# A change to a kernel

A Trainium2 kernel in raw Bass. Each change is traced through the code before it is run; then its result is given, and at the end why.

## The inputs

From the reference program:

~~~python
D_MODEL = 1024
BATCH = 1
SEQ = 1024
DEPTH = 1
N_HEADS_A = 8
N_KV_HEADS_A = 2
HEAD_DIM_A = 64
GROUP_A = N_HEADS_A // N_KV_HEADS_A
N_IDX_HEADS = 4
IDX_DIM = 64
TOPK_MAX = 256
N_HEADS_B = 8
Q_LORA = 384
KV_LORA = 256
NOPE_DIM = 64
ROPE_DIM = 32
V_DIM_B = 64
ROPE_THETA = 10000.0
D_FF = 4 * D_MODEL
PLE_DIM = 256
Q_BLOCK = 128
EPS = 1e-6
IN_SIZES = (
    N_HEADS_A * HEAD_DIM_A,
    N_KV_HEADS_A * HEAD_DIM_A,
    N_KV_HEADS_A * HEAD_DIM_A,
    N_IDX_HEADS * IDX_DIM,
    IDX_DIM,
    N_IDX_HEADS,
    Q_LORA,
    KV_LORA,
    ROPE_DIM,
    D_MODEL,
    D_MODEL,
)
D_IN = sum(IN_SIZES)
kernel_name = "hybrid_dsa_mla_gated_block"
_drawn_inputs = setup_inputs
def setup_inputs(seed: int = 0) -> dict:
    key = jax.random.key(seed)
    ks = jax.random.split(key, 20)
    x = jax.random.normal(ks[0], (BATCH, SEQ, D_MODEL), jnp.float32)
    p = jax.random.normal(ks[1], (DEPTH, BATCH, SEQ, PLE_DIM), jnp.float32)
    offsets = jax.random.randint(ks[2], (BATCH, 1), 0, 4096, dtype=jnp.int32)
    positions = (jnp.arange(SEQ, dtype=jnp.int32)[None, :] + offsets).astype(jnp.int32)
    L = DEPTH
    return {
        "x": x,
        "p": p,
        "positions": positions,
        "g_mix": _gain(ks[3], (L, D_MODEL)),
        "w_in": _dense(ks[4], (L, D_MODEL, D_IN), D_MODEL),
        "g_cq": _gain(ks[5], (L, Q_LORA)),
        "w_uq": _dense(ks[6], (L, Q_LORA, N_HEADS_B * (NOPE_DIM + ROPE_DIM)), Q_LORA),
        "g_ckv": _gain(ks[7], (L, KV_LORA)),
        "w_ukv": _dense(ks[8], (L, KV_LORA, N_HEADS_B * (NOPE_DIM + V_DIM_B)), KV_LORA),
        "w_pa": _dense(ks[9], (L, N_HEADS_A * HEAD_DIM_A, D_MODEL), N_HEADS_A * HEAD_DIM_A),
        "w_pb": _dense(ks[10], (L, N_HEADS_B * V_DIM_B, D_MODEL), N_HEADS_B * V_DIM_B),
        "w_out": _dense(ks[11], (L, D_MODEL, D_MODEL), D_MODEL),
        "g_mlp": _gain(ks[12], (L, D_MODEL)),
        "w_ff1": _dense(ks[13], (L, D_MODEL, D_FF), D_MODEL),
        "w_ff2": _dense(ks[14], (L, D_FF, D_MODEL), D_FF),
        "g_ple": _gain(ks[15], (L, D_MODEL)),
        "w_ple_gate": _dense(ks[16], (L, D_MODEL, D_MODEL), D_MODEL),
        "w_ple": _dense(ks[17], (L, PLE_DIM, D_MODEL), PLE_DIM),
        "g_final": _gain(ks[18], (D_MODEL,)),
    }
def setup_inputs(seed=0):
    import zlib
    import numpy as np
    out = dict(_drawn_inputs(seed))
    spreads = {}
    factors = {'g_cq': 8.0, 'g_ckv': 8.0, 'g_mlp': 3.407, 'g_ple': 8.0, 'g_final': 2.895}
    for name, (base, spread) in spreads.items():
        noise = np.random.default_rng([zlib.crc32(name.encode()), seed]).standard_normal(out[name].shape)
        drawn = base * np.exp(spread * noise) if base else spread * noise
        out[name] = __import__('jax').numpy.asarray(drawn.astype(out[name].dtype))
    for name, factor in factors.items():
        out[name] = (out[name] * factor).astype(out[name].dtype)
    return out
~~~

## The kernel

This version passes the check below. Parts that the changes do not touch are left out, as marked.

~~~python
from contextlib import ExitStack
import concourse.bass as bass
from concourse import mybir
P = 128
F32 = mybir.dt.float32
F32R = mybir.dt.float32r
BF16 = mybir.dt.bfloat16
I32 = mybir.dt.int32
ALU = mybir.AluOpType
ACT = mybir.ActivationFunctionType
AXIS = mybir.AxisListType
HEADS, HEAD_DIM = 8, 64
KV_HEADS_A = 2
IDX_HEADS = 4
TOPK = 256
NOPE, ROPE = 64, 32
THETA = 10000.0
# ... lines 18 to 21 left out
SCALE_B = (NOPE + ROPE) ** -0.5
# ... lines 23 to 27 left out
KT, WCOL = 4, 256
class Place:
# ... lines 30 to 35 stand in the diff
        self.start = (self.slabs, self.groups, self.turns)
    def end(self, trips):
        now = (self.slabs, self.groups, self.turns)
        assert tuple(n - s for n, s in zip(now, self.start)) == self.per, (now, self.start, self.per)
        self.slabs, self.groups, self.turns = (n + p * (trips - 1) for n, p in zip(now, self.per))
# ... lines 41 to 50 stand in the diff
        self.slabs += slabs
        if turn or not slabs:
            self.turns += 1
            done = ("turn", self.value(self.turns, self.per[2]))
        else:
            done = ("slab", self.value(self.slabs, self.per[0]))
        return n % 2, done, self.value(n // 2, per // 2), self.value(n // 2 + 1, per // 2)
def build(nc, x, p, positions, g_mix, w_in, g_cq, w_uq, g_ckv, w_ukv, w_pa, w_pb, w_out, g_mlp, w_ff1, w_ff2,
          g_ple, w_ple_gate, w_ple, g_final, out):
    _, S, D = x.shape
    FF = w_ff1.shape[2]
    QL, KVL, PL = w_uq.shape[1], w_ukv.shape[1], w_ple.shape[1]
    TT = S // P
    DT = D // P
    QT, KVT = QL // P, KVL // P
    HALF = S // 2
    HD = HEADS * HEAD_DIM
# ... lines 68 to 71 left out
    KR0 = CQ0 + QL + KVL
    G0 = KR0 + ROPE
    QB_DIM = NOPE + ROPE
    assert (S, D) == (1024, 1024) and QT == 3 and KVT == 2
    GATES_N = 2 * D // (2 * WCOL)
# ... lines 77 to 79 left out
    KEYS = [(i + 1) * P for i in range(TT)]
    SC_AT = [sum(KEYS[:i]) for i in range(TT)]
    SELECT_FROM = TOPK // P
    x2, p2, out2 = x[0], p[0, 0], out[0]
# ... lines 84 to 90 stand in the diff
        base = (nc.sbuf_base + 31) // 32 * 32
        def at(name, off, shape, dt=F32):
            return nc.alloc_sbuf_tensor_at(name, [P] + shape, dt, offset=base + off)
        W_AT, NX, R1, R2, T = 0, 24 * K, 88 * K, 136 * K, 182 * K
        MISC = 198 * K
        w_raw = [at(f"w_raw{s}", W_AT + s * 4 * K, [KT, WCOL]) for s in range(2)]
# ... lines 97 to 103 stand in the diff
        x_tok = at("x_tok", R1, [TT, D])
# ... lines 105 to 108 left out
        ckv_hi, ckv_lo = at("ckv_hi", R1, [KVT, S], F32R), at("ckv_lo", R1 + 8 * K, [KVT, S], F32R)
# ... lines 110 to 116 stand in the diff
        sc = at("sc", R2, [sum(KEYS)])
# ... lines 118 to 129 left out
        rope_a = at("rope_a", T, [S])
# ... lines 131 to 144 stand in the diff
        pick = at("pick", NX + 59 * K, [HEADS])
# ... lines 146 to 155 left out
        ident = at("ident", m, [P])
        ones = at("ones", m + 512, [P])
# ... lines 158 to 165 stand in the diff
            at0 = names.setdefault(name, (sum(v[1] for v in names.values()), n))[0]
            assert at0 + n <= COLS
            return cols[:, at0:at0 + n]
        g_cq_c, g_ckv_c = col("g_cq", QT), col("g_ckv", KVT)
        g_mlp_c, g_ple_c = col("g_mlp", DT), col("g_ple", DT)
        eps_c = col("eps")
        q_scale = col("q_scale", YT)
        inv_c = col("inv", 2)
# ... lines 174 to 176 left out
        max_c = col("max", 4)
# ... lines 178 to 187 stand in the diff
        rows = at("rows", R1 + 38 * K, [2, P])
        ps = ctx.enter_context(nc.psum_tensor("ps", [P, 8, HALF], F32))
        def bank(b, n=1):
            return ps[:, b:b + n, :].rearrange("p b n -> p (b n)")
        def tile_ps(half, j, n=1):
            return bank(4 * half + 2 * j, 2 * n)
        def sem(name):
            return ctx.enter_context(nc.semaphore(name))
        raw_loaded = [sem("raw_loaded0"), sem("raw_loaded1")]
        hi_ready, lo_ready = sem("hi_ready"), sem("lo_ready")
        slab_used, turn_done = sem("slab_used"), sem("turn_done")
        psum_free = [sem("psum_free0"), sem("psum_free1")]
# ... lines 200 to 205 left out
        ones_again = sem("ones_again")
        row_ready = sem("row_ready")
# ... lines 208 to 214 left out
        inv_copied = sem("inv_copied")
# ... lines 216 to 235 left out
        c_sum = sem("c_sum")
# ... lines 237 to 246 stand in the diff
        turned = sem("turned")
        unit_dve = sem("unit_dve")
        unit_act = sem("unit_act")
# ... lines 250 to 255 stand in the diff
        yb_hi_done = sem("yb_hi_done")
# ... lines 257 to 279 left out
        def complete(eng, done):
            eng.wait_ge(turn_done if done[0] == "turn" else slab_used, done[1])
# ... lines 282 to 296 stand in the diff
        IDX_ORDER = list(range(IDX_HEADS))
        SLOPES = [2.0 ** (-8.0 * (hd + 1) / HEADS) for hd in range(HEADS)]
        LATENTS = [(cq[:, k, :], cq_lo[:, k, :], cq_hi[:, k, :], rms_c[:, 0, :], k == 0, max(k - 1, 0), g_cq_c[:, k:k + 1])
                   for k in range(QT)]
        LATENTS += [(ckv[:, k, :], ckv_lo[:, k, :], ckv_hi[:, k, :], rms_c[:, 1, :], k == 0, QT - 1, g_ckv_c[:, k:k + 1])
# ... lines 302 to 308 stand in the diff
        N = len(STEPS)
        NB = N // 2
        BANK_BLOCKS = HALF // P
        RING = 3
        S_BANK, PV_BANK = 4, 3
        UNITS = []
        UNIT_AT = {}
# ... lines 316 to 322 stand in the diff
            for e in range(2):
# ... lines 324 to 332 left out
        for half in range(2):
# ... lines 334 to 346 left out
        def prob_t_of(n, e):
            return (prob_tb if STEPS[n][0] == "B" else prob_ta)[2 * (n % 2) + e]
# ... lines 349 to 355 stand in the diff
            return 1 + max(n for n, (b, _, q) in enumerate(STEPS) if (b, q) == (br, p))
# ... lines 357 to 359 left out
        def _(sp):
            at_ = Place()
            def load(src, nk=KT, n=WCOL):
                s, first, num, _ = at_.slab()
                if first >= 2:
                    sp.wait_ge(lo_ready, num - 1)
                sp.dma_start(w_raw[s][:, 0:nk, 0:n], src).then_inc(raw_loaded[s], 16)
            def load_kn(w, c0, n=WCOL):
                for k0 in (0, KT):
                    load(wt(w, k0, KT, c0, n), KT, n)
# ... lines 370 to 383 left out
            sp.dma_start(ka[HEAD_DIM:P, 0, :], ka[0:HEAD_DIM, 0, :]).then_inc(ka_copied, 16)
            sp.dma_start(ka[0:HEAD_DIM, 1, :], ka[HEAD_DIM:P, 1, :]).then_inc(ka_copied, 16)
            load_kn(wi, CQ0 + WCOL)
            load_kn(wi, CQ0 + 2 * WCOL, P)
            with sp.Fori(0, GATES_N) as i:
                at_.loop(i, 4, 0)
# ... lines 390 to 433 stand in the diff
                                 gates_d[bass.ds(i * 2 + br * DT, 2)].rearrange("a q n -> q a n")
                                 ).then_inc(sig_loaded, 16)
            sp.wait_ge(gate_saved, 16 * 2 * DT)
            sp.wait_ge(pv_done, NB)
# ... lines 438 to 474 left out
        def _(pool):
# ... lines 476 to 489 left out
            def lo_parts(k):
                for _ in range(k):
                    s, _, num, _ = at_.slab()
                    pool.wait_ge(hi_ready, num + 1)
                    pool.tensor_tensor(w_lo[s][:, :, :], w_raw[s][:, :, :], w_hi[s][:, :, :].bitcast(F32),
                                       ALU.subtract).then_inc(lo_ready, 1)
# ... lines 496 to 524 left out
            def lo_loop(trips, n):
                with pool.Fori(0, trips) as i:
                    at_.loop(i, n, 0)
# ... lines 528 to 540 stand in the diff
        @block.scalar
        def _(act):
            at_ = Place()
            ahead = Place()
            steps = [0]
            def link(ins):
# ... lines 547 to 555 stand in the diff
                    act.activation(w_hi[s][:, :, :], w_raw[s][:, :, :], ACT.Copy).then_inc(hi_ready, 1)
            def group(slabs=0):
                half, done, _, free = at_.group(slabs)
                complete(act, done)
                return half
# ... lines 561 to 564 left out
            for t in range(TT):
# ... lines 566 to 571 left out
                if t == 0:
                    act.wait_ge(row_ready, 1)
                act.activation(rstd_c[:, t % 2:t % 2 + 1], ss_c[:, t % 2:t % 2 + 1], ACT.Sqrt,
                               bias=eps_c, scale=1.0 / D).then_inc(row_std, 1)
                if t >= 1:
# ... lines 577 to 583 stand in the diff
            act.wait_ge(rope_arg, 2)
            link(act.activation(stage[lo:hi, :], stage[lo:hi, :], ACT.Sin, scale=inv_c[lo:hi, 1:2]))
            act.dma_start(rope_d[1], stage[lo:hi, :]).then_inc(rope_saved, 16)
            hi_parts(2)
            half = group(2)
            act.activation(qi[:, :, :].rearrange("q a n -> q (a n)"), bank(4 * half, 4), ACT.Copy).then_inc(
# ... lines 590 to 651 left out
            hi_parts(2)
# ... lines 653 to 659 stand in the diff
                for j in range(2):
                    hi_parts(2)
                    half, done, _, free = at_.group(2)
                    complete(act, done)
                    for t in range(2):
# ... lines 665 to 669 left out
                        else:
                            gate.then_inc(psum_free[half], 1)
                            freed(act, half, free)
                        act.dma_start(gates_d[bass.ds(i * 4 + n, 1)].rearrange("a q n -> q (a n)"),
                                      stage[:, :]).then_inc(gate_saved, 16)
# ... lines 675 to 709 stand in the diff
            def copy_turned(n, e):
# ... lines 711 to 838 left out
        def _(dve):
            at_ = Place()
            steps = [0]
            def link(ins):
                steps[0] += 1
                ins.then_inc(dve_step, 1)
                dve.wait_ge(dve_step, steps[0])
            def group(slabs=0, turn=False):
                half, done, _, free = at_.group(slabs, turn)
                complete(dve, done)
                return half
            dve.memset(eps_c, EPS).then_inc(row_ready, 1)
# ... lines 851 to 859 stand in the diff
            def x_lo(t):
                half, _, _, _ = at_.group()
                dve.wait_ge(n_hi_done, t + 1)
                dve.tensor_tensor(n_lo[:, :, t * P:(t + 1) * P],
                                  bank(4 * half, 2).rearrange("q (k n) -> q k n", k=DT),
# ... lines 865 to 871 stand in the diff
                link(dve.reciprocal(r, r))
                dve.scalar_tensor_tensor(x_tok[:, t, :], x_tok[:, t, :], r, gmix_row[:, :], ALU.mult,
                                         ALU.mult).then_inc(x_scaled, 1)
# ... lines 875 to 882 left out
            def distances(i):
                d = sc[:, SC_AT[i]:SC_AT[i] + KEYS[i]]
                link(dve.tensor_scalar(d, pos_f[:, 0:KEYS[i]], neg_pos[:, i:i + 1], None, ALU.add))
# ... lines 886 to 892 stand in the diff
                link(dve.tensor_scalar(turns, ang, 0.15915494309189535, quarter, ALU.mult, ALU.add))
# ... lines 894 to 896 left out
                link(dve.scalar_tensor_tensor(arg, turns, -TWO_PI_2, arg, ALU.mult, ALU.add))
# ... lines 898 to 906 stand in the diff
            dve.wait_ge(wi_copied, 1)
# ... lines 908 to 939 left out
            for f, i in enumerate(FAR):
# ... lines 941 to 951 left out
# ... lines 952 to 985 stand in the diff
                    if UNITS[u][0] == "dve":
                        k0, k1 = tiles_of(i, half)
                        if n >= 2:
                            dve.wait_ge(pv_done, n - 1)
# ... lines 990 to 1007 left out
            for n in range(N + 1):
                for e in range(2):
# ... lines 1010 to 1020 left out
                    else:
                        if n >= NB + 2:
                            dve.wait_ge(turned, turned_after(n - 2, e))
                        if n == NB and e == 0:
                            dve.wait_ge(near_masked, SELECT_FROM)
                        link(dve.tensor_tensor_reduce(prob_of(n, e)[:, 0:w], s, sc[:, SC_AT[i]:SC_AT[i] + w], 1.0,
                                                      LOWEST, ALU.subtract, ALU.max, top))
                        dve.tensor_scalar(shift, top, -SLOPES[hd], None, ALU.mult).then_inc(shift_ready, 1)
                if n == N:
# ... lines 1030 to 1036 stand in the diff
                                         pick[0:2 * HEADS, :].unsqueeze(2).to_broadcast([2 * HEADS, HEADS, HEAD_DIM])))
# ... lines 1038 to 1151 left out
        def _(pe):
            at_ = Place()
            def group():
                half, _, before, _ = at_.group()
                freed(pe, half, before)
                return half
            def product(half, tiles, slabs, moving, open_=False, first_wait=None, after=None):
                total = sum(nk for nk in slabs)
                k = 0
                for nk in slabs:
                    s, _, num, _ = at_.slab()
                    pe.wait_ge(lo_ready, num + 1)
                    for kk in range(nk):
                        if first_wait:
                            first_wait(k)
                        xh, xl = moving(k)
                        for j, (c, w) in enumerate(tiles):
                            wh, wl = w_hi[s][:, kk, c:c + w], w_lo[s][:, kk, c:c + w]
                            for wm, xm, a, z in ((wh, xh, True, False), (wh, xl, False, False), (wl, xh, False, True)):
                                for t in range(2):
                                    last = pe.matmul(bank(4 * half + 2 * j + t)[0:w, :], wm,
                                                     xm[:, t * HALF:(t + 1) * HALF],
                                                     start=(k == 0 and a), stop=(k == total - 1 and z and not open_))
                        if after:
                            after(k)
                        k += 1
                    last.then_inc(slab_used, 1)
# ... lines 1179 to 1181 left out
            def project(tiles=FULL, wait=None, moving=normed):
                half = group()
                product(half, tiles, (KT, KT), moving, first_wait=wait)
# ... lines 1185 to 1191 stand in the diff
                half = group()
# ... lines 1193 to 1231 left out
                last = pe.transpose(bank(4 * half, 2)[:, t * P:(t + 1) * P], va_features[:, t * P:(t + 1) * P], ident[:, :])
# ... lines 1233 to 1243 stand in the diff
            for c in range(2):
                for t in range(2):
# ... lines 1246 to 1290 stand in the diff
                q = slice(i * P, (i + 1) * P)
                if n == NB:
                    pe.wait_ge(prob_ready, 2 * n)
# ... lines 1294 to 1444 left out
~~~

## The check

Each version is built for the chip and then run in the instruction-level simulator with its race detector on. The run must end, and the outputs must be finite and agree with the reference within bounds. A version can fail by a data race, a semaphore race, a deadlock, NaN or inf, wrong values, a read of memory that it has not written, or a refusal by the build. The simulator fills memory that was never written with NaN and refuses most reads of bytes that still belong to an earlier tile.

## Change 1, to the kernel above

~~~diff
--- before.py
+++ after.py
@@ -30,6 +30,7 @@
     def __init__(self):
         self.slabs = self.groups = self.turns = 0
         self.i, self.per = None, (0, 0, 0)
+        self.more = [0, 0]
     def loop(self, i, slabs=0, groups=0, turns=0):
         assert slabs % 2 == 0 and groups % 2 == 0
         self.i, self.per = i, (slabs, groups, turns)
@@ -41,10 +42,11 @@
         self.i, self.per = None, (0, 0, 0)
     def value(self, first, per):
         return first if self.i is None or per == 0 else self.i * per + first
-    def slab(self):
+    def slab(self, dmas=1):
         n, per = self.slabs, self.per[0]
         self.slabs += 1
-        return n % 2, n, self.value(n, per), self.value(16 * (n // 2 + 1), 8 * per)
+        self.more[n % 2] += dmas - 1
+        return n % 2, n, self.value(n, per), self.value(16 * (n // 2 + 1 + self.more[n % 2]), 8 * per)
     def group(self, slabs=0, turn=False):
         n, per = self.groups, self.per[1]
         self.groups += 1
@@ -84,7 +86,7 @@
     wi, uq, ukv, pa, pb, wo = w_in[0], w_uq[0], w_ukv[0], w_pa[0], w_pb[0], w_out[0]
     f1, f2, pg, pw = w_ff1[0], w_ff2[0], w_ple_gate[0], w_ple[0]
     gates_d = nc.dram_tensor("gates_scratch", (2 * D // P, P, S), F32, kind="Internal").ap()
-    rope_d = nc.dram_tensor("rope_scratch", (2, ROPE, S), F32, kind="Internal").ap()
+    rope_d = nc.dram_tensor("rope_scratch", (2, P, S), F32, kind="Internal").ap()
     ctx = ExitStack()
     with ctx:
         K = 1024
@@ -97,7 +99,9 @@
         w_hi = [at(f"w_hi{s}", W_AT + (8 + s * 4) * K, [KT, WCOL], F32R) for s in range(2)]
         w_lo = [at(f"w_lo{s}", W_AT + (16 + s * 4) * K, [KT, WCOL], F32R) for s in range(2)]
         n_hi, n_lo = at("n_hi", NX, [DT, S], F32R), at("n_lo", NX + 32 * K, [DT, S], F32R)
-        qb, kvb = at("qb", NX, [HEADS, S]), at("kvb", NX + 32 * K, [HEADS, S])
+        qn, kn = at("qn", NX, [HEADS // 2, S]), at("kn", NX + 16 * K, [HEADS // 2, S])
+        qr, qr_other = at("qr", NX + 32 * K, [2, S]), at("qr_other", NX + 40 * K, [2, S])
+        vb = at("vb", NX + 48 * K, [TT, HD])
         merged_hi = at("merged_hi", NX, [DT, S], F32R)
         n2_hi, n2_lo = at("n2_hi", NX + 32 * K, [DT, S], F32R), at("n2_lo", NX, [DT, S], F32R)
         ya_hi, ya_lo = at("ya_hi", NX + 32 * K, [YT, S], F32R), at("ya_lo", NX + 48 * K, [YT, S], F32R)
@@ -110,7 +114,6 @@
         ckv, cq = at("ckv", R1 + 8 * K, [KVT, S]), at("cq", R1 + 28 * K, [QT, S])
         cq_hi, cq_lo = at("cq_hi", R1 + 16 * K, [QT, S], F32R), at("cq_lo", R1 + 28 * K, [QT, S], F32R)
         rms_c = at("rms_c", R1 + 40 * K, [2, S])
-        vb = at("vb", R1, [TT, HD])
         yb_hi, yb_lo = at("yb_hi", R1 + 16 * K, [YT, S], F32R), at("yb_lo", R1 + 32 * K, [YT, S], F32R)
         yb = at("yb", R1 + 32 * K, [YT, S])
         h = at("h", R1, [DT, S])
@@ -131,14 +134,14 @@
         rope_k = at("rope_k", T + 4 * K, [S])
         rope_r = at("rope_r", T + 8 * K, [S])
         rope_cos, rope_sin = at("rope_cos", T + 4 * K, [S]), at("rope_sin", T + 8 * K, [S])
-        swap = [at("swap0", MISC + 4 * K, [S]), at("swap1", R1 + 40 * K, [S])]
-        kr = at("kr", T + 12 * K, [S])
+        rope_t = at("rope_t", T, [S])
+        perm = at("perm", T + 12 * K, [P])
+        kr = at("kr", MISC + 4 * K, [S])
         prob_b = [at(f"prob_b{e}", T + 4 * e * K, [S]) for e in range(2)]
         prob_a = [at(f"prob_a{j}", NX + 4 * j * K, [S]) for j in range(4)]
-        prob_tb = [at(f"prob_tb{j}", off, [S]) for j, off in enumerate((T + 8 * K, T + 12 * K, R1 + 28 * K, MISC + 4 * K))]
+        prob_tb = [at(f"prob_tb{j}", off, [S]) for j, off in enumerate((T + 8 * K, T + 12 * K, R1 + 28 * K, R1))]
         prob_ta = [at(f"prob_ta{j}", NX + (32 + 4 * j) * K, [S]) for j in range(4)]
         ya = at("ya", NX + 16 * K, [YT, S])
-        sums_a = at("sums_a", NX + 58 * K + 768, [TT, HEADS])
         spread = at("spread", NX + 56 * K, [YT, 2, HEAD_DIM], F32R)
         inv_f = at("inv_f", NX + 58 * K, [TT, HEADS])
         inv_hl = at("inv_hl", NX + 58 * K + 256, [TT, 2, HEADS], F32R)
@@ -158,8 +161,8 @@
         ident_b = at("ident_b", m + 1024, [P], BF16)
         causal_b = at("causal_b", m + 1280, [P], BF16)
         small = m + 1536
-        COLS = 64
-        assert base + small + 4 * (COLS + 24) <= nc.sbuf_usable_end
+        COLS = 72
+        assert base + small + 4 * (COLS + 14) <= nc.sbuf_usable_end
         cols = at("cols", small, [COLS])
         names = {}
         def col(name, n=1):
@@ -178,10 +181,11 @@
         shift_c = col("shift", 4)
         neg_pos = col("neg_pos", TT)
         q_norm = col("q_norm", TT)
+        kv_norm = col("kv_norm", TT)
+        count_c = col("count", TT - SELECT_FROM)
         bar_i = at("bar_i", small + 4 * COLS, [TT - TOPK // P], I32)
         bar_f = bar_i.bitcast(F32)
-        count_c = at("count", small + 4 * (COLS + 8), [TT - TOPK // P])
-        drop_i = at("drop", small + 4 * (COLS + 16), [TT - TOPK // P], I32)
+        drop_i = at("drop", small + 4 * (COLS + 8), [TT - TOPK // P], I32)
         w_tok = at("w_tok", R1 + 32 * K, [TT, IDX_HEADS])
         pos_i = at("pos_i", R1 + 33 * K, [S], I32)
         pos_ci = at("pos_ci", R1 + 37 * K, [TT], I32)
@@ -237,10 +241,12 @@
         gate_ready = sem("gate_ready")
         gate_saved = sem("gate_saved")
         table_loaded = sem("table_loaded")
-        swap_loaded = [sem("swap_loaded0"), sem("swap_loaded1")]
         rope_done = sem("rope_done")
-        q_norm_turned = sem("q_norm_turned")
-        kr_copied = sem("kr_copied")
+        qr_in = sem("qr_in")
+        kr_w_loaded = sem("kr_w_loaded")
+        kr_in = sem("kr_in")
+        perm_ready = sem("perm_ready")
+        qr_copied = sem("qr_copied")
         s_ready = sem("s_ready")
         shift_ready = sem("shift_ready")
         prob_ready = sem("prob_ready")
@@ -250,6 +256,7 @@
         pv_done = sem("pv_done")
         y_copied = sem("y_copied")
         norm_ready = sem("norm_ready")
+        kv_inverted = sem("kv_inverted")
         y_norm = sem("y_norm")
         y_hi_done = sem("y_hi_done")
         y_split = sem("y_split")
@@ -282,15 +289,16 @@
         def freed(eng, half, count):
             if not isinstance(count, int) or count > 0:
                 eng.wait_ge(psum_free[half], count)
+        def flat(slab):
+            return slab[:, :, :].rearrange("q k c -> q (k c)")
         def wt(w, k0, nk, c0, n):
             return w[k0 * P:(k0 + nk) * P, :].rearrange("(k q) c -> q k c", q=P)[:, :, bass.ds(c0, n)]
         VA_GROUP = TT + 6
-        SUM_GROUP = VA_GROUP + 3 + 2 * GATES_N
-        KR_GROUP = SUM_GROUP + 1
-        LATENT_HEADS = [(kind, g) for kind in ("q", "kv", "vt") for g in range(HEADS // 2)]
-        KV_GROUP, UQ_GROUP, VT_GROUP = ([KR_GROUP + 1 + LATENT_HEADS.index((kind, g)) for g in range(HEADS // 2)]
-                                        for kind in ("kv", "q", "vt"))
-        OUT_GROUP = KR_GROUP + 1 + len(LATENT_HEADS) + DT
+        SUM_GROUP = VA_GROUP + 3
+        NORM_GROUP = SUM_GROUP + 1
+        KR_GROUP = NORM_GROUP + 1 + 2 * GATES_N
+        LATENT_GROUPS = ["kr", "q_rope", "swap_k", "q_nope", "swap_q", "q_nope", "k_nope", "k_nope", "v", "v"]
+        OUT_GROUP = KR_GROUP + len(LATENT_GROUPS) + DT
         RMS_GROUPS = (OUT_GROUP + 2 * OUT_N, OUT_GROUP + 2 * OUT_N + 2 + 6 * FFN)
         FIN_GROUP = RMS_GROUPS[1] + 1 + 4 * OUT_N
         SQ3 = 2 * OUT_N + 1
@@ -302,7 +310,6 @@
                     for k in range(KVT)]
         def free_count(g):
             return g // 2 + 1
-        ROPES = [kr] + [qb[:, hd, :] for hd in range(HEADS)]
         PAIRS = HEADS // 2
         ORDER = [(TT - 1 - g, g) for g in reversed(range(TT // 2))]
         STEPS = [(br, i, p) for br in "BA" for big, small in ORDER for p in range(PAIRS) for i in (big, small)]
@@ -316,7 +323,7 @@
         def add_unit(engine, *key):
             UNIT_AT[key] = len(UNITS)
             UNITS.append((engine, 1 + sum(1 for u in UNITS if u[0] == engine)))
-        INV_B = NB + 3
+        INV_B = NB + 4
         SPREAD_B = [INV_B + 2 + p for p in range(PAIRS)]
         for n in range(1, N + 1):
             br, i, p = STEPS[n - 1]
@@ -349,7 +356,8 @@
         def wait_copies(engine, u):
             engine.wait_ge(unit_act if UNITS[u][0] == "act" else unit_dve, UNITS[u][1])
         def sums_of(br):
-            return ones[:, 0:TT * HEADS].rearrange("q (t h) -> q t h", t=TT) if br == "B" else sums_a[:, :, :]
+            at0 = TT * HEADS * "BA".index(br)
+            return ones[:, at0:at0 + TT * HEADS].rearrange("q (t h) -> q t h", t=TT)
         def y_of(br):
             return yb if br == "B" else ya
         def y_steps(br, p):
@@ -390,44 +398,44 @@
                 for j in range(2):
                     load_kn(wi, i * (2 * WCOL) + (G0 + j * WCOL))
                 at_.end(GATES_N)
-            load_kn(wi, KR0 - NOPE, QB_DIM)
+            for k0 in range(0, DT, KT):
+                s, _, num, _ = at_.slab()
+                sp.wait_ge(lo_ready, num - 1)
+                for g in range(P // ROPE):
+                    if g == P // ROPE - 1:
+                        sp.wait_ge(kr_w_loaded, 16 * g * (k0 // KT + 1))
+                    sp.dma_start(w_raw[s][:, :, g * ROPE:(g + 1) * ROPE], wt(wi, k0, KT, KR0, ROPE)
+                                 ).then_inc(raw_loaded[s] if g == P // ROPE - 1 else kr_w_loaded, 16)
             sp.wait_ge(rope_saved, 32)
             sp.wait_ge(dist_ready, TT - SELECT_FROM)
-            lo, mid, hi = NOPE, NOPE + ROPE // 2, QB_DIM
-            sp.dma_start(rope_cos[lo:hi, :], rope_d[0]).then_inc(table_loaded, 16)
-            sp.dma_start(rope_sin[lo:hi, :], rope_d[1]).then_inc(table_loaded, 16)
-            def swap_halves(n):
-                if n >= 2:
-                    sp.wait_ge(rope_done, n - 1)
-                b = n % 2
-                sp.dma_start(swap[b][lo:mid, :], ROPES[n][mid:hi, :]).then_inc(swap_loaded[b], 16)
-                sp.dma_start(swap[b][mid:hi, :], ROPES[n][lo:mid, :]).then_inc(swap_loaded[b], 16)
-            def load_kv(g):
-                load(wt(ukv, 0, KVT, g * WCOL, WCOL), KVT)
-            def load_q(g):
-                load(wt(uq, 0, QT, g * 2 * QB_DIM, 2 * QB_DIM), QT, 2 * QB_DIM)
-            load_q(0)
-            load_q(1)
-            freed(sp, KR_GROUP % 2, free_count(KR_GROUP))
-            swap_halves(0)
+            sp.dma_start(rope_cos[:, :], rope_d[0]).then_inc(table_loaded, 16)
+            sp.dma_start(rope_sin[:, :], rope_d[1]).then_inc(table_loaded, 16)
+            s, _, num, _ = at_.slab()
+            sp.wait_ge(lo_ready, num - 1)
+            for k in range(QT):
+                sp.dma_start(w_raw[s][:, k, :].rearrange("q (h c) -> q h c", c=ROPE),
+                             uq[k * P:(k + 1) * P, :].rearrange("q (h c) -> q h c", c=QB_DIM)[:, :, NOPE:QB_DIM]
+                             ).then_inc(raw_loaded[s], 16)
             for g in range(HEADS // 2):
-                if g + 2 < HEADS // 2:
-                    load_q(g + 2)
-                else:
-                    load_kv(g - 2)
-                freed(sp, UQ_GROUP[g] % 2, free_count(UQ_GROUP[g]))
-                swap_halves(2 * g + 1)
-                if g == 3:
-                    load_kv(2)
-                swap_halves(2 * g + 2)
-            load_kv(3)
+                s, _, num, _ = at_.slab()
+                sp.wait_ge(lo_ready, num - 1)
+                for k in range(QT):
+                    sp.dma_start(w_raw[s][:, k, 0:P].rearrange("q (e c) -> q e c", c=NOPE),
+                                 uq[k * P:(k + 1) * P, :].rearrange("q (h c) -> q h c", c=QB_DIM)
+                                 [:, 2 * g:2 * g + 2, 0:NOPE]).then_inc(raw_loaded[s], 16)
+            for k in range(KVT):
+                s, _, num, _ = at_.slab()
+                sp.wait_ge(lo_ready, num - 1)
+                for side in range(2):
+                    sp.dma_start(flat(w_raw[s])[:, side * HD:(side + 1) * HD].rearrange("q (h c) -> q h c", c=NOPE),
+                                 ukv[k * P:(k + 1) * P, :].rearrange("q (h c) -> q h c", c=2 * NOPE)
+                                 [:, :, side * NOPE:(side + 1) * NOPE]).then_inc(raw_loaded[s], 16)
+            sp.wait_ge(rope_done, 3)
+            for u in range(2):
+                sp.dma_start(qr_other[HEAD_DIM:P, u, :], qr[0:HEAD_DIM, u, :]).then_inc(qr_copied, 16)
+                sp.dma_start(qr_other[0:HEAD_DIM, u, :], qr[HEAD_DIM:P, u, :]).then_inc(qr_copied, 16)
             load(wt(pb, 0, KT, 0, WCOL))
             load(wt(pa, 0, KT, 0, WCOL))
-            sp.wait_ge(rope_done, 1)
-            for g in range(HEADS // 2):
-                freed(sp, VT_GROUP[g] % 2, free_count(VT_GROUP[g]))
-                for hd in (2 * g, 2 * g + 1):
-                    sp.dma_start(kvb[lo:hi, hd, :], kr[lo:hi, :]).then_inc(kr_copied, 16)
             def load_gates(i):
                 for br in range(2):
                     sp.dma_start(sig_ab[:, br, :, :],
@@ -528,13 +536,13 @@
                     lo_parts(n)
                     at_.end(trips)
             lo_loop(GATES_N, 4)
-            lo_parts(HEADS + 2)
-            pool.wait_ge(norm_ready, 1)
-            pool.memset(ones[:, 0:TT * HEADS], 1.0).then_inc(ones_again, 1)
+            lo_parts(HEADS + 1)
             for k in range(YT):
                 pool.wait_ge(yb_hi_done, k + 1)
                 pool.tensor_tensor(yb_lo[:, k, :], yb[:, k, :], yb_hi[:, k, :].bitcast(F32),
                                    ALU.subtract).then_inc(yb_split, 1)
+            pool.wait_ge(norm_ready, 2)
+            pool.memset(ones[:, :], 1.0).then_inc(ones_again, 1)
             lo_parts(DT - 2)
             for trips, n in ((OUT_N, 4), (FFN, 8), (OUT_N, 6)):
                 lo_loop(trips, n)
@@ -547,9 +555,9 @@
                 steps[0] += 1
                 ins.then_inc(act_step, 1)
                 act.wait_ge(act_step, steps[0])
-            def hi_parts(k):
+            def hi_parts(k, dmas=1):
                 for _ in range(k):
-                    s, first, num, filled = ahead.slab()
+                    s, first, num, filled = ahead.slab(dmas)
                     act.wait_ge(raw_loaded[s], filled)
                     if first >= 2:
                         act.wait_ge(slab_used, num - 1)
@@ -577,7 +585,7 @@
                     x_hi(t - 1)
             hi_parts(2)
             x_hi(TT - 1)
-            lo, hi = NOPE, QB_DIM
+            lo, hi = 0, P
             act.wait_ge(rope_arg, 1)
             link(act.activation(rope_r[lo:hi, :], rope_r[lo:hi, :], ACT.Sin))
             act.dma_start(rope_d[0], rope_r[lo:hi, :]).then_inc(rope_saved, 16)
@@ -653,7 +661,13 @@
             half = group(2)
             latent(4, tile_ps(half, 0), half)
             latent_hi(4, half)
-            act.wait_ge(c_sum, 3)
+            half = group()
+            act.activation(rms_c[:, 0, :], tile_ps(half, 0), ACT.Sqrt, bias=eps_c, scale=1.0 / QL)
+            act.activation(rms_c[:, 1, :], tile_ps(half, 1), ACT.Sqrt, bias=eps_c, scale=1.0 / KVL).then_inc(
+                psum_free[half], 1)
+            half = group()
+            act.activation(q_norm, tile_ps(half, 0)[:, 0:TT], ACT.Copy, scale=1.0 / SCALE_B)
+            act.activation(kv_norm, tile_ps(half, 0)[:, TT:2 * TT], ACT.Copy).then_inc(psum_free[half], 1)
             with act.Fori(0, GATES_N) as i:
                 at_.loop(i, 4, 2)
                 ahead.loop(i, 4)
@@ -675,35 +689,32 @@
                         act.wait_ge(gate_saved, i * 64 + 16 * (n + 1))
                 at_.end(GATES_N)
                 ahead.end(GATES_N)
-            half = group()
-            act.activation(rms_c[:, 0, :], tile_ps(half, 0), ACT.Sqrt, bias=eps_c, scale=1.0 / QL)
-            act.activation(rms_c[:, 1, :], tile_ps(half, 1), ACT.Sqrt, bias=eps_c, scale=1.0 / KVL).then_inc(
-                psum_free[half], 1)
+            hi_parts(1, QT)
+            half = group(2)
+            act.activation(kr[:, :], tile_ps(half, 0), ACT.Copy).then_inc(kr_in, 1)
+            act.wait_ge(kr_in, 1)
+            act.sem_inc(psum_free[half], 1)
+            hi_parts(2, QT)
+            half = group(1)
+            act.activation(qr[:, :, :].rearrange("q u n -> q (u n)"), bank(4 * half, 4), ACT.Copy).then_inc(qr_in, 1)
+            act.wait_ge(qr_in, 1)
+            act.sem_inc(psum_free[half], 1)
+            at_.group()
+            for g in range(2):
+                hi_parts(2, QT if g == 0 else 2)
+                half = group(2)
+                act.activation(qn[:, 2 * g:2 * g + 2, :].rearrange("q u n -> q (u n)"), bank(4 * half, 4),
+                               ACT.Copy).then_inc(psum_free[half], 1)
+                at_.group()
+            at_.group()
+            act.wait_ge(kv_inverted, 1)
+            for g in range(2):
+                half = group(2 * g)
+                for j in range(4):
+                    t = 4 * g + j
+                    last = act.activation(vb[:, t, :], bank(4 * half + j), ACT.Copy, scale=kv_norm[:, t:t + 1])
+                last.then_inc(psum_free[half], 1)
             hi_parts(2)
-            half = group(2)
-            act.activation(kr[lo:hi, :], tile_ps(half, 0)[lo:hi, :], ACT.Copy)
-            act.wait_ge(q_norm_turned, 1)
-            act.activation(q_norm, tile_ps(half, 1)[:, 0:TT], ACT.Copy,
-                           scale=1.0 / SCALE_B).then_inc(psum_free[half], 1)
-            def values(g):
-                half = group()
-                for j in range(2):
-                    hd = 2 * g + j
-                    last = act.activation(vb[:, :, hd * HEAD_DIM:(hd + 1) * HEAD_DIM],
-                                          bank(4 * half + j).rearrange("q (t n) -> q t n", t=TT), ACT.Copy)
-                last.then_inc(psum_free[half], 1)
-            for kind, g in LATENT_HEADS:
-                if kind == "vt":
-                    values(g)
-                    continue
-                hi_parts(1)
-                if kind == "kv":
-                    at_.group(1)
-                    continue
-                half = group(1)
-                for j in range(2):
-                    last = act.activation(qb[0:QB_DIM, 2 * g + j, :], tile_ps(half, j)[0:QB_DIM, :], ACT.Copy)
-                last.then_inc(psum_free[half], 1)
             def copy_unit(u, dst, src):
                 act.wait_ge(turned, u + 1)
                 act.activation(dst, src, ACT.Copy).then_inc(unit_act, 1)
@@ -851,9 +862,10 @@
             link(dve.memset(rows[0:1, :, :], 0.0))
             half_rope = ROPE // 2
             for j in range(half_rope):
-                dve.memset(rows[0:1, 0, NOPE + j:NOPE + j + half_rope + 1:half_rope], THETA ** (-j / half_rope))
-            dve.memset(rows[0:1, 1, NOPE:NOPE + half_rope], -1.0)
-            dve.memset(rows[0:1, 1, NOPE + half_rope:QB_DIM], 1.0).then_inc(row_ready, 1)
+                dve.memset(rows[0:1, 0, j:P:half_rope], THETA ** (-j / half_rope))
+            signs = rows[0:1, 1, :].rearrange("q (g h j) -> q g h j", h=2, j=half_rope)
+            dve.memset(signs[:, :, 0, :], -1.0)
+            dve.memset(signs[:, :, 1, :], 1.0).then_inc(row_ready, 1)
             for t in range(YT):
                 for j in range(2):
                     dve.memset(q_scale[j * HEAD_DIM:(j + 1) * HEAD_DIM, t:t + 1], SCALE_A / SLOPES[2 * t + j])
@@ -865,7 +877,7 @@
                                   n_hi[:, :, t * P:(t + 1) * P].bitcast(F32), ALU.subtract).then_inc(psum_free[half], 1)
             dve.wait_ge(gains_loaded, 16)
             dve.wait_ge(col_done, 1)
-            dve.tensor_copy(inv_c[0:QB_DIM, :], bank(2)[0:QB_DIM, 0:2]).then_inc(inv_copied, 1)
+            dve.tensor_copy(inv_c, bank(2)[:, 0:2]).then_inc(inv_copied, 1)
             for t in range(TT):
                 dve.wait_ge(row_std, t + 1)
                 r = rstd_c[:, t % 2:t % 2 + 1]
@@ -886,7 +898,7 @@
                 return dve.scalar_tensor_tensor(d, d, -1.0, d, ALU.mult, ALU.max)
             for i in range(SELECT_FROM):
                 distances(i).then_inc(near_dist, 1)
-            lo, hi = NOPE, QB_DIM
+            lo, hi = 0, P
             ang, turns = rope_a[lo:hi, :], rope_k[lo:hi, :]
             link(dve.tensor_scalar(ang, pos_f[lo:hi, :], inv_c[lo:hi, 0:1], None, ALU.mult))
             for arg, quarter in ((rope_r[lo:hi, :], 0.25), (stage[lo:hi, :], 0.0)):
@@ -898,9 +910,9 @@
                 link(dve.scalar_tensor_tensor(arg, turns, -TWO_PI_3, arg, ALU.mult, ALU.add))
                 link(dve.tensor_scalar(arg, arg, quarter * 2 * 3.141592653589793, PI, ALU.add, ALU.min))
                 dve.tensor_scalar(arg, arg, -PI, None, ALU.max).then_inc(rope_arg, 1)
-            for slabs in [2] * 6 + [0] + [2] * (2 + 2 * GATES_N) + [0] + [2]:
+            for slabs in [2] * 6 + [0] + [2] * 2 + [0] * 2 + [2] * (2 * GATES_N):
                 at_.group(slabs)
-            assert at_.groups == KR_GROUP + 1
+            assert at_.groups == KR_GROUP
             dve.wait_ge(wi_done, 1)
             dve.tensor_scalar(w_tok[:, :, :].rearrange("q t h -> q (t h)"), bank(7)[:, 0:TT * IDX_HEADS],
                               (IDX_HEADS * HEAD_DIM) ** -0.5, None, ALU.mult).then_inc(wi_copied, 1)
@@ -952,34 +964,44 @@
                 link(dve.tensor_scalar(s_i, pos_f[:, 0:e], neg_pos[:, i:i + 1], None, ALU.add))
                 link(dve.scalar_tensor_tensor(s_i, s_i, -1.0, s_i, ALU.mult, ALU.max))
                 dve.scalar_tensor_tensor(s_i, work, -NEG, s_i, ALU.mult, ALU.max).then_inc(dist_ready, 1)
-            freed(dve, SUM_GROUP % 2, free_count(SUM_GROUP))
+            freed(dve, NORM_GROUP % 2, free_count(NORM_GROUP))
             link(dve.reciprocal(rms_c[:, 1, :], rms_c[:, 1, :]))
-            def rope(n):
-                rows_, sw = ROPES[n][lo:hi, :], swap[n % 2][lo:hi, :]
-                dve.wait_ge(swap_loaded[n % 2], 32 * (n // 2 + 1))
-                link(dve.tensor_tensor(sw, sw, rope_sin[lo:hi, :], ALU.mult))
-                link(dve.tensor_tensor(rows_, rows_, rope_cos[lo:hi, :], ALU.mult))
-                dve.tensor_tensor(rows_, rows_, sw, ALU.add).then_inc(rope_done, 1)
-            for kind, g in LATENT_HEADS:
-                if kind == "q":
-                    half, _, _, free = at_.group(1)
-                    if g == 0:
-                        freed(dve, KR_GROUP % 2, free_count(KR_GROUP))
-                        link(dve.reciprocal(q_norm, q_norm))
-                        dve.wait_ge(table_loaded, 32)
-                        rope(0)
-                    if g < HEADS // 2 - 1:
-                        rope(2 * g + 1)
-                        rope(2 * g + 2)
-                elif kind == "kv":
-                    half = group(1)
-                    for j in range(2):
-                        last = dve.tensor_tensor(kvb[:, 2 * g + j, :], tile_ps(half, j), rms_c[:, 1, :], ALU.mult)
-                    last.then_inc(psum_free[half], 1)
-                    if g < 2:
-                        rope(HEADS - 1 + g)
+            link(dve.reciprocal(kv_norm, kv_norm))
+            dve.sem_inc(kv_inverted, 1)
+            link(dve.reciprocal(q_norm, q_norm))
+            dve.wait_ge(gate_saved, 16 * 2 * DT)
+            halves = [m[:, :].rearrange("q (g h j) -> q g h j", h=2, j=half_rope) for m in (perm, ident)]
+            for side in range(2):
+                dve.tensor_copy(halves[0][:, :, side, :], halves[1][:, :, 1 - side, :]).then_inc(perm_ready, 1)
+            def rope(n, half, j):
+                x = kr[:, :] if n == 0 else qr[:, n - 1, :]
+                if n:
+                    dve.wait_ge(rope_done, n)
+                ins = dve.tensor_tensor(rope_t[:, :], tile_ps(half, j), rope_sin[:, :], ALU.mult)
+                if n != 1:
+                    link(ins)
+                    dve.sem_inc(psum_free[half], 1)
                 else:
-                    at_.group()
+                    link(ins)
+                link(dve.tensor_tensor(x, x, rope_cos[:, :], ALU.mult))
+                dve.tensor_tensor(x, x, rope_t[:, :], ALU.add).then_inc(rope_done, 1)
+            dve.wait_ge(table_loaded, 32)
+            at_.group(2)
+            at_.group(1)
+            half = group()
+            rope(0, half, 0)
+            at_.group(2)
+            half = group()
+            rope(1, half, 0)
+            rope(2, half, 1)
+            at_.group(2)
+            for g in range(2):
+                half = group()
+                for j in range(2):
+                    last = dve.tensor_tensor(kn[:, 2 * g + j, :], tile_ps(half, j), rms_c[:, 1, :], ALU.mult)
+                last.then_inc(psum_free[half], 1)
+            at_.group()
+            at_.group(2)
             def copy_turned(n):
                 i = STEPS[n][1]
                 for e, half, u in turn_units(n):
@@ -1030,7 +1052,8 @@
                     invert_sums("A")
                 if n >= 1:
                     copy_turned(n - 1)
-                if n == NB + 1:
+                if n == NB + 2:
+                    dve.wait_ge(pv_done, NB)
                     link(dve.tensor_tensor(pick[0:2 * HEADS, :], ident[0:2 * HEADS, 0:HEADS],
                                            ident[0:2 * HEADS, HEADS:2 * HEADS], ALU.add))
                     link(dve.tensor_copy(spread[0:2 * HEADS, :, :, :].rearrange("q p e d -> q (p e) d"),
@@ -1185,7 +1208,7 @@
             pe.wait_ge(consts_ready, 4)
             pe.wait_ge(row_ready, 2)
             for c in range(2):
-                last = pe.matmul(bank(2)[0:QB_DIM, c:c + 1], rows[0:1, c, 0:QB_DIM], ones[0:1, 0:1],
+                last = pe.matmul(bank(2)[:, c:c + 1], rows[0:1, c, :], ones[0:1, 0:1],
                                  start=True, stop=True)
             last.then_inc(col_done, 1)
             for t in range(TT):
@@ -1233,11 +1256,6 @@
             last.then_inc(turn_done, 1)
             project()
             project(((0, P),))
-            with pe.Fori(0, GATES_N) as i:
-                at_.loop(i, 4, 2, 2)
-                project()
-                project()
-                at_.end(GATES_N)
             half = group()
             pe.wait_ge(c_sum, 3)
             pe.wait_ge(c_sq, QT + KVT)
@@ -1246,45 +1264,112 @@
                     last = pe.matmul(bank(4 * half + 2 * c + t), ones[:, :], rms_c[:, c, t * HALF:(t + 1) * HALF],
                                      start=True, stop=True)
             last.then_inc(turn_done, 1)
-            project(((0, QB_DIM),))
+            half = group()
             freed(pe, SUM_GROUP % 2, free_count(SUM_GROUP))
-            for t in range(TT):
-                last = pe.matmul(tile_ps((at_.groups - 1) % 2, 1)[:, t:t + 1], rms_c[0:1, 0, t * P:(t + 1) * P],
-                                 ones[0:1, 0:1], start=True, stop=True)
-            last.then_inc(q_norm_turned, 1)
+            for c in range(2):
+                for t in range(TT):
+                    last = pe.matmul(tile_ps(half, 0)[:, c * TT + t:c * TT + t + 1],
+                                     rms_c[0:1, c, t * P:(t + 1) * P], ones[0:1, 0:1], start=True, stop=True)
+            last.then_inc(turn_done, 1)
+            with pe.Fori(0, GATES_N) as i:
+                at_.loop(i, 4, 2, 2)
+                project()
+                project()
+                at_.end(GATES_N)
+            def three(outs, sides, first, last):
+                (wh, wl), xs2 = sides
+                for w, x, a, z in ((wh, 0, True, False), (wh, 1, False, False), (wl, 0, False, True)):
+                    for t, o in enumerate(outs):
+                        ins = pe.matmul(o, w, xs2[x][:, t * HALF:(t + 1) * HALF], start=first and a, stop=last and z)
+                return ins
+            def both(s):
+                return flat(w_hi[s]), flat(w_lo[s])
+            def swap_rows(half, j, x):
+                for t in range(2):
+                    last = pe.matmul(bank(4 * half + 2 * j + t), perm[:, :], x[:, t * HALF:(t + 1) * HALF],
+                                     start=True, stop=True)
+                return last
+            half = group()
+            for k0 in range(2):
+                s, _, num, _ = at_.slab()
+                pe.wait_ge(lo_ready, num + 1)
+                for kk in range(KT):
+                    k = k0 * KT + kk
+                    last = three([bank(4 * half + t) for t in range(2)],
+                                 ((w_hi[s][:, kk, 0:P], w_lo[s][:, kk, 0:P]), normed(k)), k == 0, k == DT - 1)
+                last.then_inc(slab_used, 1)
+            half = group()
             pe.wait_ge(c_lo, QT + KVT)
-            for kind, g in LATENT_HEADS:
+            product(half, FULL, (QT,), lambda k: (cq_hi[:, k, :], cq_lo[:, k, :]))
+            half = group()
+            pe.wait_ge(perm_ready, 2)
+            pe.wait_ge(kr_in, 1)
+            swap_rows(half, 0, kr).then_inc(turn_done, 1)
+            def q_nope():
                 half = group()
-                if kind == "kv":
-                    product(half, FULL, (KVT,), lambda k: (ckv_hi[:, k, :], ckv_lo[:, k, :]))
-                elif kind == "q":
-                    product(half, ((0, QB_DIM), (QB_DIM, QB_DIM)), (QT,),
-                            lambda k: (cq_hi[:, k, :], cq_lo[:, k, :]))
-                else:
-                    freed(pe, KV_GROUP[g] % 2, free_count(KV_GROUP[g]))
-                    for j in range(2):
-                        for t in range(TT):
-                            last = pe.transpose(bank(4 * half + j)[:, t * HEAD_DIM:(t + 1) * HEAD_DIM],
-                                                kvb[HEAD_DIM:P, 2 * g + j, t * P:(t + 1) * P],
-                                                ident[HEAD_DIM:P, HEAD_DIM:P])
+                for j in range(2):
+                    s, _, num, _ = at_.slab()
+                    pe.wait_ge(lo_ready, num + 1)
+                    for k in range(QT):
+                        last = three([bank(4 * half + 2 * j + t) for t in range(2)],
+                                     ((w_hi[s][:, k, 0:P], w_lo[s][:, k, 0:P]), (cq_hi[:, k, :], cq_lo[:, k, :])), k == 0, k == QT - 1)
+                    last.then_inc(slab_used, 1)
+            q_nope()
+            half = group()
+            pe.wait_ge(qr_in, 1)
+            for u in range(2):
+                last = swap_rows(half, u, qr[:, u, :])
+            last.then_inc(turn_done, 1)
+            q_nope()
+            kv_slabs = [at_.slab() for _ in range(KVT)]
+            for _, _, num, _ in kv_slabs:
+                pe.wait_ge(lo_ready, num + 1)
+            for g in range(2):
+                half = group()
+                for j in range(2):
+                    for k in range(KVT):
+                        pair = [w[:, (2 * g + j) * P:(2 * g + j + 1) * P] for w in both(kv_slabs[k][0])]
+                        last = three([bank(4 * half + 2 * j + t) for t in range(2)],
+                                     (pair, (ckv_hi[:, k, :], ckv_lo[:, k, :])), k == 0, k == KVT - 1)
+                last.then_inc(turn_done, 1)
+            for g in range(2):
+                half = group()
+                for k in range(KVT):
+                    wh, wl = [w[:, HD:2 * HD] for w in both(kv_slabs[k][0])]
+                    for j in range(4):
+                        tok = slice((4 * g + j) * P, (4 * g + j + 1) * P)
+                        xh, xl = ckv_hi[:, k, tok], ckv_lo[:, k, tok]
+                        for x, w, a, z in ((xh, wh, True, False), (xh, wl, False, False), (xl, wh, False, True)):
+                            last = pe.matmul(bank(4 * half + j), x, w, start=k == 0 and a, stop=k == KVT - 1 and z)
+                    if g == 1:
+                        last.then_inc(slab_used, 1)
+                if g == 0:
                     last.then_inc(turn_done, 1)
             for half in range(2):
                 freed(pe, half, (at_.groups + 1 - half) // 2)
-            pe.wait_ge(kr_copied, 16 * HEADS)
-            pe.wait_ge(rope_done, HEADS + 1)
+            pe.wait_ge(qr_copied, 64)
+            pe.wait_ge(rope_done, 3)
             pe.wait_ge(ka_copied, 32)
             def scores_b(n):
                 _, i, p = STEPS[n]
                 q = slice(i * P, (i + 1) * P)
+                chunks = [(c, min(HALF, KEYS[i] - c)) for c in range(0, KEYS[i], HALF)]
+                own, other = (qr, qr_other) if p % 2 == 0 else (qr_other, qr)
+                for c, w in chunks:
+                    for e in range(2):
+                        if c == 0 and n >= 1:
+                            pe.wait_ge(prob_ready, 2 * (n - 1) + e + 1)
+                        r = slice(e * HEAD_DIM, (e + 1) * HEAD_DIM)
+                        pe.matmul(bank(S_BANK + 2 * e + c // HALF)[:, 0:w], qn[r, p, q], kn[r, p, c:c + w],
+                                  start=True, stop=False)
                 for e in range(2):
-                    hd, b = 2 * p + e, S_BANK + 2 * e
-                    if n >= 1:
-                        pe.wait_ge(prob_ready, 2 * (n - 1) + e + 1)
-                    for c in range(0, KEYS[i], HALF):
-                        w = min(HALF, KEYS[i] - c)
-                        pe.matmul(bank(b + c // HALF)[:, 0:w], qb[0:QB_DIM, hd, q], kvb[0:QB_DIM, hd, c:c + w],
-                                  start=True, stop=c + w < KEYS[i])
-                    pe.matmul(bank(b, 2)[:, i * P:(i + 1) * P], ident_b[:, :], causal_b[:, :],
+                    for lower, (c, w) in enumerate(chunks):
+                        r = slice(lower * HEAD_DIM + e * ROPE, lower * HEAD_DIM + (e + 1) * ROPE)
+                        pe.matmul(bank(S_BANK + 2 * e + c // HALF)[:, 0:w],
+                                  (other if lower else own)[r, p // 2, q], kr[r, c:c + w],
+                                  start=False, stop=c + w <= i * P)
+                for e in range(2):
+                    pe.matmul(bank(S_BANK + 2 * e, 2)[:, i * P:(i + 1) * P], ident_b[:, :], causal_b[:, :],
                               start=False, stop=True).then_inc(s_ready, 1)
             def scores_a(n):
                 _, i, p = STEPS[n]
~~~

### Trace

1. The hunks, in order.
- `Place`: `more`, `slab(dmas)`; raises the `raw_loaded` targets.
- `rope_d` becomes (2, P, S).
- Buffers: `qn` NX+0, `kn` NX+16K, `qr` NX+32K, `qr_other` NX+40K, `vb` NX+48K; `rope_t` T, `perm` T+12K, `kr` MISC+4K, `prob_tb[3]` R1; `sums_a` goes.
- Columns: COLS 72, `kv_norm`, `count` inside it.
- Semaphores: seven new, four dropped.
- Groups renumbered; INV_B NB+4; A's sums go to `ones[:, 64:128]`.
- SP: new weight loads and the `qr_other` copies. Pool: 9 lo parts, later `ones` memset.
- ACT, DVE, PE: SUM and NORM move before the gates; new latent stage; `scores_b` split by row tile.

2. Fill counts. Call the slabs after the gates a0..a10: two for kr, one q_rope, four q_nope, two kv, then pb and pa. For kr, three DMAs raise `kr_w_loaded` and SP waits 48, then 96, before the fourth raises `raw_loaded`; 16 is then enough. ACT's loop stays two slabs ahead, so a0 and a1 are converted when the gates end. `hi_parts(1, QT)` takes a2, two more calls take a3..a6 with three DMAs each, and `hi_parts(2, 2)` takes kv. `more` includes the slab's own extra before the target is formed, so each wait is the full total. SP refills a slot only after `lo_ready >= num - 1`, so no later fill can satisfy it.

3. Can Pool lose a slab? The old tail after the loop was 10, followed by DT-2 = 6; the old post-loop loads were 2 kr + 8 latent + 8 merge = 18. Thus the passing loop ran two slabs ahead, and its 10 meant 8 latent + pb + pa. Now 1+4+2+2 = 9. The count closes. An odd total flips later slots, but every engine takes the slot from `n % 2`, and loop strides remain even.

4. Groups. VA 14, SUM 17, NORM 18, gates 19..26, KR 27. DVE skips 6+1+2+2+8 = 19 after 8 x groups: 27, as asserted. Each engine then visits kr, q_rope, swap_k, q_nope, swap_q, q_nope, k, k, v, v. ACT's `group(2 * g)` expects a turn for the first v and two slabs for the second; PE gives `turn_done` when g == 0 and `slab_used` per k when g == 1. The final group count is 37, and PE waits 19 frees on half 0 and 18 on half 1. OUT_GROUP moves 47 to 45, keeping its parity.

5. Does the interleaving hang? a3 needs a1 used and a4 needs a2, used by q_rope before ACT reaches that group. a5 and a6 need the first q_nope, which needs swap_k issued; that needs `kr_in`, already raised. swap_q needs swap_k's bank, freed by DVE in `rope(0)`. The second q_nope needs the first freed, which ACT does in g = 0. k0 needs swap_q freed, which `rope(2)` does; `rope(1)` deliberately does not. v0 and v1 need k0 and k1, freed by DVE. DVE raises `kv_inverted` before its rope work. No cycle appears.

6. Does `kr` at MISC+4K overwrite something DVE still reads? The old `swap0` there was written after `dist_ready`. ACT now writes kr after `hi_parts(1, QT)`, whose slab SP loads only after `sp.wait_ge(dist_ready, TT - SELECT_FROM)`. The old order survives through that load.

7. Norms. ACT drops `act.wait_ge(c_sum, 3)`, but PE's SUM waits for it and ACT then waits on SUM's turn. PE's earlier `c_sq` wait has its producers left out; c_sum was already due before the gates. NORM reads `rms_c[0:1, c]` after SUM is freed. DVE inverts `rms_c` only after NORM is freed. The reciprocals give q_norm = SCALE_B/std and kv_norm = 1/std; ACT waits `kv_inverted`.

8. Rope. `perm` swaps 16-blocks and is symmetric, so its transpose does no harm. `rows[0:1, 0, j:P:half_rope]` repeats the 16 frequencies in all eight blocks; signs are -1, +1 per 32 rows. The tables cover 128 partitions, and DVE waits `table_loaded` 32. perm replaces bytes at T+12K after `gate_saved` 256 = 16·16. In-place products on kr and qr follow the swap turn, so PE has read them.

9. Weights and layout. kr's four copies fill 128 rows. q_rope puts head 4u+h at partitions 32h. For p = 0, `own` row 32e is head e. For p = 1, qr_other's low half is qr rows 64..127, giving head 2+e. With the upper chunk, p = 0 uses qr_other rows 64+32e, again head e. The four copies raise `qr_copied` to 64. kv slabs hold eight 64-wide K heads at 0..511 and V heads at 512..1023. V's output is token-major, which matches `vb[:, t, :]`.

10. `scores_b`, step i = 7: chunks (0,512), (512,512); NoPE starts all four banks, rope accumulates, and chunk 0 closes because 512 <= 896. The mask closes chunk 1. For i = 0, one chunk of 128 stays open until the mask. K=32 operands start at 0, 32, 64 or 96, which the Trainium skill's TensorE page allows.

11. Can different row tiles write one bank together, the collision in the Trainium skill's PSUM page? Adjacent NoPE matmuls of e = 0 and 1 use different banks. At i = 7 the rows 64..95 write into bank 5 follows the e = 1 NoPE on overlapping rows and a rope matmul on rows 0..31. At i = 0, rows 32..63 write bank 6 soon after rows 64..127 did; the rope matmul of e = 0 stands between and itself shares rows with the first NoPE. TensorE matmuls start and complete in program order, but that alone does not prove the row tiles' writes never overlap. This remains a small risk.

12. Reused memory. qn, qr and vb cover n_hi/n_lo only after kr's product. prob_tb[3] covers ckv_hi after V. prob_a and prob_ta cover qn and qr only in branch A, ordered through s_ready or turned. pick and spread lie in vb: DVE waits `pv_done` NB at NB+2. This cannot stall, since the DVE units of `copy_turned(NB+1)` already require it. INV_B moves by the same one step. A's sums no longer sit in vb; Pool resets all of `ones` after `norm_ready` 2, whose second increment is in lines left out.

13. Space. cols: 72+14 = 86 words against 64+24 = 88, so the end that the assert checks falls by 8 bytes. Printed columns are 28 + 4+4+8+8+8+6 = 66, leaving six for the left-out names. That total cannot be formed.

14. No certain fault was found. The riskiest access is the rope accumulation from other row tiles, held by the bank-alternating order and the in-order matmuls; next come kr's write, closed by the q_rope load behind `dist_ready`, and the unseen column count. The forecast is a pass, with a refusal or a bank conflict as the main alternatives.

Verdict before the run: it passes the check (chance of passing: 68 in 100).

### Result

The version passed the check. It also gave the right result on a Trainium2 chip.

## Why change 1 passed

A near version failed with a data race:

~~~text
PsumBankConflict: PSUM bank conflict (core 0): PE WRITE(ps) and the earlier PE WRITE(ps) both use PSUM bank 4, partitions 0-31, and nothing orders them: the earlier instruction is PE instruction #1853 and engine PE is only synchronized with PE instructions through #1850. PSUM collision: two Tensor Engine matmuls from different row tiles (stationary operands at SBUF partitions 0 and 64, tiling mode 32x128) write the same PSUM bank quadrant (partitions 0-127 and 0-127) without ordering. The PE array runs different row tiles of one tiling mode concurrently; on trn2 this is NRT error 1004 (PSUM_COLLISION) at 4 or more fp32 columns per matmul and silently wrong sums at 1-2 columns.
[cut]
~~~

From that version to this one:

~~~diff
--- before.py
+++ after.py
@@ -1354,5 +1354,4 @@
                 _, i, p = STEPS[n]
                 q = slice(i * P, (i + 1) * P)
-                w0 = min(HALF, KEYS[i])
                 chunks = [(c, min(HALF, KEYS[i] - c)) for c in range(0, KEYS[i], HALF)]
                 own, other = (qr, qr_other) if p % 2 == 0 else (qr_other, qr)
@@ -1364,9 +1363,8 @@
                         pe.matmul(bank(S_BANK + 2 * e + c // HALF)[:, 0:w], qn[r, p, q], kn[r, p, c:c + w],
                                   start=True, stop=False)
-                pieces = chunks if len(chunks) == 2 else [(0, w0 // 2), (w0 // 2, w0 - w0 // 2)]
                 for e in range(2):
-                    for lower, (c, w) in enumerate(pieces):
+                    for lower, (c, w) in enumerate(chunks):
                         r = slice(lower * HEAD_DIM + e * ROPE, lower * HEAD_DIM + (e + 1) * ROPE)
-                        pe.matmul(bank(S_BANK + 2 * e + c // HALF)[:, c % HALF:c % HALF + w],
+                        pe.matmul(bank(S_BANK + 2 * e + c // HALF)[:, 0:w],
                                   (other if lower else own)[r, p // 2, q], kr[r, c:c + w],
                                   start=False, stop=c + w <= i * P)
~~~

The easiest break is in `scores_b`: inside one bank, rope matmuls on different 32-row tiles. The deciding rule is in the message and the Trainium skill's PSUM page alike: different row tiles of one tiling mode run concurrently and must not write one bank quadrant unordered.

In this version `enumerate(chunks)` ties the row tile to the bank. With two chunks, e = 0 writes bank 4 from rows 0 to 31 and bank 5 from rows 64 to 95; e = 1 writes bank 6 from rows 32 to 63 and bank 7 from rows 96 to 127. With one chunk (i from 0 to 3) only `lower` = 0 exists. NoPE uses 64-row tiles, likewise one tile per bank, so each bank sees one row tile per mode.

The near version's `pieces` cut a single chunk into two halves. Both have `c // HALF` equal to 0, so for e = 0 rows 0 and 64 both write bank 4, back to back. That fits the reported bank, partitions 0 and 64, and mode 32x128. The message does not name i; likely a step with i up to 3. Disjoint columns do not help, because the conflict is per bank and quadrant.

The trace in hindsight. The forecast was right. Step 11 found the deciding place but left it open as "a small risk". It traced the banks and rows correctly, yet did not separate the 64-row NoPE mode from the 32-row rope mode; within each mode every bank has one row tile. The result and the chip run settle that doubt.

Step 14 is false where it says the rope writes are "held by the bank-alternating order and the in-order matmuls". Program order holds nothing here: the near version's writes were in order on PE and were refused. One row tile per bank per mode holds it.

The column count in step 13 and the second `norm_ready` increment in step 12 rested on left-out lines; the pass settles both. Step 3's two-slab lead was inferred with left-out loads. The recounted sums agree. Step 1 miscounts the semaphores: the diff adds six (`qr_in`, `kr_w_loaded`, `kr_in`, `perm_ready`, `qr_copied`, `kv_inverted`), not seven; nothing else in the trace rests on that number.

To carry over. When a change splits a matmul's contraction over row tiles, list for each PSUM bank which row tiles of one tiling mode write it with nothing ordering them, at the shortest width as well as the longest; disjoint columns or program order on PE do not make two such tiles safe.
